# Two-layer trunk: gated MLP, RG-LRU recurrence and feed-forward blocks

A Trainium2 kernel in raw Bass, and a series of changes to it. Each change is traced through the code, then its result is given.

The kernel runs a gated-MLP layer and an RG-LRU layer, each followed by a feed-forward block, over `TT` tokens held transposed in `xT`. Weights stream by DMA into four `stage` slots; the scalar engine copies each unit to `whi` (`split_hi`, counted by `hi_ready`), and the vector engine writes the remainder to `wlo` (`split_lo`, counted by `lo_ready`). The tensor engine multiplies high and low parts into PSUM banks and counts units in `unit_done`; the vector and scalar engines empty bank pairs and count that in `pair_free`. Each norm sums squares into `acc`, turns them into per-token sums (`token_sums`), roots and reciprocals, and spreads the result over partitions in `BC` and `rb`. Each engine runs its own instruction stream, and hand-placed semaphore counts order the streams against one another.

## The inputs

The reference program's inputs, by name, type and shape:

~~~text
x_prompt: float32 [1, 512, 1024]
x_sample: float32 [8, 8, 1024]
state_conv: float32 [1, 8, 3, 1024]
state_h: float32 [1, 8, 1024]
norm_gains: float32 [2, 4, 1024]
gm_w_in: float32 [1, 1024, 6144]
gm_b_in: float32 [1, 6144]
gm_ln_g: float32 [1, 3072]
gm_ln_b: float32 [1, 3072]
gm_w_s: float32 [1, 8, 128, 128]
gm_b_s: float32 [1, 8, 128]
gm_w_out: float32 [1, 3072, 1024]
rg_w_in: float32 [1, 1024, 2048]
rg_conv_w: float32 [1, 4, 1024]
rg_conv_b: float32 [1, 1024]
rg_w_a: float32 [1, 8, 128, 128]
rg_b_a: float32 [1, 8, 128]
rg_w_x: float32 [1, 8, 128, 128]
rg_b_x: float32 [1, 8, 128]
rg_lambda: float32 [1, 1024]
rg_w_out: float32 [1, 1024, 1024]
ffn_w_in: float32 [2, 1024, 5632]
ffn_w_out: float32 [2, 2816, 1024]
~~~

## The kernel

This version passes the check below. Parts that the changes do not touch are left out, as marked.

~~~python
from contextlib import ExitStack
import concourse.bass as bass
from concourse import mybir
F32 = mybir.dt.float32
F32R = mybir.dt.float32r
ALU = mybir.AluOpType
ACT = mybir.ActivationFunctionType
P = 128
EPS = 1e-6
BANK = 512
def plan(D, DG, DFF):
    counts = [("V", DG // 384 * 4), ("U", DG // P), ("GO", 2 * (DG // 256)), ("FI0", 2 * DFF // P),
              ("FO0", 2 * 12), ("RI", 2 * D // P), ("RO", 2 * (D // 256)), ("FI1", 2 * DFF // P),
              ("FO1", 2 * 12)]
    base, slots = {}, []
    for name, n in counts:
        base[name] = len(slots)
        for j in range(n):
            slots.append(j % 3 if name == "U" else len(slots) % 4)
    base["END"] = len(slots)
    return base, slots
def trunk_kernel(nc, x_prompt, x_sample, state_conv, state_h, norm_gains,
# ... lines 23 to 26 left out
    _, T, D = x_prompt.shape
    NB, NS, _ = x_sample.shape
    TS = NB * NS
    TT = T + TS
    HT = TT // 2
    KD = D // P
    DG = gm_w_out.shape[1]
    DFF = ffn_w_out.shape[1]
    GRP = gm_w_s.shape[1]
    GW = DG // GRP
    FG = GW // P
    KF = DFF // P
    CW = rg_conv_w.shape[1]
    NC = T // P
    NT = NC + 1
    assert TS == 64 and D == 1024 and GW == 384 and KF == 22 and CW == 4
    base, slot_of = plan(D, DG, DFF)
    def slot(n):
        return slot_of[n]
    def slot_free(n):
        return n - 2 if base["U"] <= n < base["GO"] + 3 else n - 3
    def landings(n):
        return sum(s == slot_of[n] for s in slot_of[:n + 1])
    with ExitStack() as ctx:
        def sb(name, shape, dt=F32):
            return ctx.enter_context(nc.sbuf_tensor(name, shape, dt))
        def sem(name):
            return ctx.enter_context(nc.semaphore(name))
# ... lines 55 to 57 left out
        GSLOT = FG * TT
        ZW = NT * GW
# ... lines 60 to 89 left out
        ps = ctx.enter_context(nc.psum_tensor("ps", [P, 8, BANK], F32))
        wideA = wide[:, :]
        psf = ps[:, :, :].rearrange("p b n -> p (b n)")
        def TOK(q):
            return ps[:, 0, HT:HT + NT] if q % 2 else ps[:, 7, HT:HT + NT]
        BC = psf[:, 6 * BANK:6 * BANK + TT]
        diag = tmp[:, :, :].rearrange("p a n -> p (a n)")[:, 0:NT * P]
        def bc3(ap2, n):
            return ap2.unsqueeze(2).to_broadcast([ap2.shape[0], ap2.shape[1], n])
        def halves(ap2):
            return ap2.rearrange("p (h n) -> p h n", h=2)
        def pair(m, lo=0, hi=HT):
            return ps[:, 2 * m:2 * m + 2, lo:hi]
        def wtile(k):
            return wideA[:, bass.ds(k * TT, TT)]
        def yt(k):
            return yb[:, bass.ds(k * TT, TT)]
        def z(g, t):
            rows = P if t < NC else TS
            return wide[0:rows, bass.ds(g * ZW + (GSLOT + t * GW), GW)]
# ... lines 110 to 118 left out
        XB = T + CW - 1 + NB * (NS + CW - 1)
        XBP = T + CW - 1
# ... lines 121 to 124 left out
        def xb_p(h, k, n=T):
            return wide[:, h * XB + k:h * XB + k + n]
        def xb_s(h):
            return wide[:, h * XB + XBP:(h + 1) * XB].rearrange("p (b t) -> p b t", b=NB)
        def xbt(h):
            return wide[:, h * XB:h * XB + TT]
        def xc(h):
            return wide[:, XC0 + h * TT:XC0 + (h + 1) * TT]
        def gate(h):
            return wide[:, GATE0 + h * TT:GATE0 + (h + 1) * TT]
        def wg(mat, h):
            return wide[:, WG0 + (mat * KD + h) * P:WG0 + (mat * KD + h + 1) * P]
        def gain(layer, i, k):
            c = (layer * 4 + i) * KD + k
            return par[:, c:c + 1]
# ... lines 140 to 160 left out
        blk_landed = sem("wsblk_landed")
        consts = sem("consts_ready")
        par1_turned, par1_ready = sem("par1_turned"), sem("par1_ready")
        par2_turned, par2_ready = sem("par2_turned"), sem("par2_ready")
# ... lines 165 to 168 left out
        rtok_ready = sem("rtok_ready")
        bc_done, rb_ready = sem("bc_done"), sem("rb_ready")
        v_tile_done, z_evicted, z_act = sem("v_tile_done"), sem("z_evicted"), sem("z_activated")
        z_stats, var_ready, lnstd_ready, ln_ready = sem("z_stats"), sem("var_ready"), sem("lnstd_ready"), sem("lnr_ready")
# ... lines 173 to 197 left out
        for name, add in (("U", (GRP, GRP, GRP, DG // P)), ("GO", (2,) * 4), ("FI0", (KF // 2,) * 4),
                          ("FO0", (2,) * 4), ("RI", (8,) * 4), ("RO", (2,) * 4), ("FI1", (KF // 2,) * 4),
                          ("FO1", (2,) * 4)):
            free0[name] = list(count)
            count = [a + b for a, b in zip(count, add)]
        free0["END"] = list(count)
        NORM = {"V": 0, "GO": 1, "FI0": 2, "FO0": 3, "RI": 4, "RO": 5, "FI1": 6, "FO1": 7}
        pair3_used = {1: free0["FI0"][3], 3: free0["RI"][3], 5: free0["FI1"][3], 7: free0["END"][3]}
        HSET = {"V": 0, "FI0": 1, "RI": 2, "FI1": 3}
        USED = {"GO": 0, "FO0": 1, "RO": 2, "FO1": 3}
        AB = {"GO": 0, "FO0": 24, "RO": 48, "FO1": 56}
        KO = {"GO": DG // P, "FO0": KF, "RO": KD, "FO1": KF}
# ... lines 210 to 214 left out
        OUT_BANK = [0, 1, 2, 3, 6, 4, 5, 7, 0, 1]
        def out_by_act(b):
            return b < NT or b % 2 == 1
        def out_tile(b):
            hf, c = divmod(b, NT)
            return xin[c][:, hf * 4 * P:(hf + 1) * 4 * P]
        def out_bank(b):
            return ps[0:P if b % NT < NC else TS, OUT_BANK[b], :]
        block = ctx.enter_context(nc.Block())
        @block.sync
        def _(sp):
# ... lines 226 to 230 left out
            def rows(w, r0, nk, c0, width):
                return w[r0:r0 + nk * P, bass.ds(c0, width)].rearrange("(k p) c -> p k c", p=P)
# ... lines 233 to 264 left out
            def out_phase(name, w):
                units = out_units(name)
                first, per = base[name], len(units)
                with sp.Fori(0, 2) as i:
                    c0 = sp.snap(i * (4 * P))
                    seen = [sp.snap(i * per + slot_free(first + j)) for j in range(per)]
                    for j, (k, nk) in enumerate(units):
                        sp.wait_ge(lo_ready, seen[j])
                        sp.dma_start(stage[:, slot(first + j), 0:nk * 4 * P].rearrange("p (k c) -> p k c", c=4 * P),
                                     rows(w, k * P, nk, c0, 4 * P)).then_inc(landed[slot(first + j)], 16)
            def ffn_col(i, c):
                return i * (2 * P) + (c * P if c < 2 else DFF + (c - 2) * P)
# ... lines 277 to 287 left out
            in_phase(base["FI1"], ffn_w_in[1], ffn_col, KF // 2, 4)
            out_phase("FO1", ffn_w_out[1])
            sp.wait_ge(so_copied, 1)
            st = wide[0:36, NT * D:(NT + 1) * D]
# ... lines 292 to 305 left out
        def _(pe):
            def mm(out, w, x, start, stop):
                return pe.matmul(out, w, x, start=start, stop=stop)
# ... lines 309 to 316 left out
            def token_sums(q):
                for c in range(NT):
                    if c in (0, 2):
                        pe.wait_ge(sq_added, 8 * q + (7 if c == 0 else 8))
                    last = mm(TOK(q)[:, c:c + 1], acc[:, c * P:(c + 1) * P], ones[:, 0:1], True, True)
                last.then_inc(tok_done, 1)
            def spread(q):
# ... lines 324 to 327 left out
                mm(BC[:, T:TT], ones[0:TS, :], diag[0:TS, T:TT], True, True).then_inc(bc_done, 1)
            pe.wait_ge(consts, 3)
            pe.wait_ge(par1_landed, 32)
            pe.transpose(ps[:, 0, 0:88], praw1, ident[0:88, 0:88]).then_inc(par1_turned, 1)
            pe.wait_ge(xs_landed, 16)
            for k in range(KD):
                last = pe.transpose(ps[:, 7, k * TS:(k + 1) * TS], xin[NC][:, k * P:(k + 1) * P], ident[0:TS, 0:TS])
            last.then_inc(x_turned, 1)
            pe.wait_ge(x_landed, 16 * NC)
            def turn_x(k):
                if k >= 2:
                    pe.wait_ge(x_ready, k)
                for c in range(NC):
                    last = pe.transpose(ps[:, 5 + k % 2, c * P:(c + 1) * P], xin[c][:, k * P:(k + 1) * P], ident[:, :])
                last.then_inc(x_turned, 1)
            turn_x(0)
            turn_x(1)
            def v_group(g, first, i=0):
                for j in range(4):
                    n = 4 * g + j
                    pe.wait_ge(lo_ready, i * 4 + (n + 1))
                    for kk in range(2):
                        k = 2 * j + kk
                        if first:
                            if k + 2 < KD:
                                turn_x(k + 2)
                            pe.wait_ge(h_lo, k + 1)
                        wh = whi[:, slot(n), kk * GW:(kk + 1) * GW]
                        wl = wlo[:, slot(n), kk * GW:(kk + 1) * GW]
                        for t in range(NT):
                            if k == KD - 1 and first and t == 1:
                                token_sums(0)
                            if k == 0 and first and t == 0:
                                pe.wait_ge(par1_ready, 1)
                            if k == 0 and not first:
                                pe.wait_ge(z_evicted, i * NT + (NT * (g - 1) + t + 1))
                            r = P if t < NC else TS
                            o = ps[0:r, t, 0:GW]
                            c = slice(t * P, t * P + r)
                            mm(o, hh[:, k, c], wh, k == 0, False)
                            mm(o, hl[:, k, c], wh, False, False)
                            last = mm(o, hh[:, k, c], wl, False, k == KD - 1)
                            if k == KD - 1 and t < NC:
                                last.then_inc(v_tile_done, 1)
                    last.then_inc(unit_done, 1)
            v_group(0, True)
            v_group(1, False)
            spread(0)
            pe.wait_ge(ws_masked, 1)
            for g in range(GRP):
                at = 4 * BANK + BANK + g * P if g < 4 else 6 * BANK + g * P - 4 * P
                if g == 4:
                    pe.wait_ge(rb_ready, 1)
                last = pe.transpose(psf[:, at:at + P], wraw[:, g, :], ident[:, :])
                if g == 3:
# ... lines 383 to 400 left out
            def u_body(i, first=False, last_body=False):
                for c in range(6):
                    n = base["U"] + c
                    m = c % 3
                    pe.wait_ge(lo_ready, i * 6 + (n + 1))
                    if first and c < 3:
                        pe.wait_ge(z_evicted, NT * (GRP - 1) + min(2 * c + 2, NT))
                    else:
                        pe.wait_ge(pair_free[m], i * 2 + (c // 3))
                    for k in range(KD):
                        at = three(m, whi[:, slot(n), k * P:(k + 1) * P], wlo[:, slot(n), k * P:(k + 1) * P],
                                   k, k == 0, k == KD - 1)
                        if last_body and c == 5 and k % 2 and k < KD - 1:
                            at.then_inc(h_pair_used, 1)
                    at.then_inc(unit_done, 1)
                    if first and c < 2:
                        continue
                    if c % 3 == 2:
                        pe.wait_ge(ln_done, i * (2 * NT) + (c // 3 + 1) * NT)
                    gshift, f = divmod(c - 2, 3)
                    if first and c == 2:
                        pe.wait_ge(blk_landed, 16 * NB)
                        pe.wait_ge(rb_ready, 1)
                    mix(i * 6 + (c - 2), f, gshift % 2, i * 2 + gshift)
            u_body(0, first=True)
# ... lines 426 to 430 left out
            def out_phase(name):
                units = out_units(name)
                first, per = base[name], len(units)
                with pe.Fori(0, 2) as i:
                    def part(j, kk, m):
                        k, at = units[j][0] + kk, kk * 4 * P + m * P
                        return three(m, whi[:, slot(first + j), at:at + P], wlo[:, slot(first + j), at:at + P],
                                     2 * (j % 4) + kk, k == 0, k == KO[name] - 1)
                    for j in range(per - 2):
                        pe.wait_ge(lo_ready, i * per + (first + j + 1))
                        pe.wait_ge(a_lo, i * per + (AB[name] + j + 1))
                        for kk in range(units[j][1]):
                            for m in range(4):
                                if j == 0 and kk == 0:
                                    pe.wait_ge(pair_free[m], i + free0[name][m])
                                last = part(j, kk, m)
                        last.then_inc(unit_done, 1)
                    pe.wait_ge(lo_ready, i * per + (first + per))
                    pe.wait_ge(a_lo, i * per + (AB[name] + per))
                    for m in range(4):
                        for j in (per - 2, per - 1):
                            for kk in range(units[j][1]):
                                last = part(j, kk, m)
                            if m == 3:
                                last.then_inc(unit_done, 1)
                        if m < 3:
                            last.then_inc(y_tile_done, 1)
                token_sums(NORM[name])
                spread(NORM[name])
            def first_tiles(name):
                n, q, h0 = base[name], NORM[name], KD * HSET[name]
                def part(m, k):
                    return three(m, whi[:, slot(n + m), k * P:(k + 1) * P], wlo[:, slot(n + m), k * P:(k + 1) * P],
                                 k, k == 0, k == KD - 1)
# ... lines 465 to 487 left out
                spread(q)
                pe.wait_ge(rb_ready, q + 1)
                tile_unit(n + 3, 3, free0[name][3], last_unit=False)
            def tile_unit(n, m, freed, last_unit, i=0, per=0):
                pe.wait_ge(lo_ready, i * per + (n + 1))
                pe.wait_ge(pair_free[m], freed)
                for k in range(KD):
                    last = three(m, whi[:, slot(n), k * P:(k + 1) * P], wlo[:, slot(n), k * P:(k + 1) * P],
                                 k, k == 0, k == KD - 1)
                    if last_unit and k % 2 and k < KD - 1:
                        last.then_inc(h_pair_used, 1)
                last.then_inc(unit_done, 1)
            def ffn_in(name):
                first_tiles(name)
                nb = KF // 2
                with pe.Fori(1, nb - 1) as i:
                    for c in range(4):
                        tile_unit(base[name] + c, c, i + free0[name][c], False, i, 4)
                for c in range(4):
                    tile_unit(base[name] + 4 * (nb - 1) + c, c, nb - 1 + free0[name][c], c == 3)
# ... lines 508 to 523 left out
                    last.then_inc(gates_done, 1)
                    e += 1
            for u in range(9, 16):
                tile_unit(base["RI"] + u, e % 4, f0[e % 4] + e // 4, u == 15)
                e += 1
            out_phase("RO")
            ffn_in("FI1")
            out_phase("FO1")
            for k in range(KD):
                last = pe.transpose(ps[0:36, 4 + k // 4, (k % 4) * P:(k % 4 + 1) * P], sout[:, k, :], ident[:, :])
            last.then_inc(so_turned, 1)
            for k in range(KD):
                pe.wait_ge(x_last[k % 2], k // 2 + 1)
                if k == 4:
                    pe.wait_ge(so_copied, 1)
                    pe.wait_ge(out_act, 2)
                for c in range(NT):
                    r = P if c < NC else TS
                    if k == 0 and c == NC:
                        pe.wait_ge(rb_ready, NORM["FO1"] + 1)
                    last = pe.transpose(out_bank(c + NT * (k // 4))[:, (k % 4) * P:(k % 4 + 1) * P],
                                        xT[:, k, c * P:c * P + r], ident[:, :])
                    if k % 4 == 3:
                        last.then_inc(out_turned, 1)
        @block.scalar
        def _(act):
            def split_hi(n, width=1024, i=0, per=0):
                s = slot(n)
                turns = {0: 0, 4: 1, 6: 2}[per]
                act.wait_ge(landed[s], i * (16 * turns) + 16 * landings(n))
                if n >= 4:
                    act.wait_ge(unit_done, i * per + slot_free(n))
                act.activation(whi[:, s, 0:width], stage[:, s, 0:width], ACT.Copy).then_inc(hi_ready, 1)
            def width_of(n):
                for name in ("FO0", "FO1"):
                    if base[name] <= n < base[name] + 24 and (n - base[name]) % 12 >= 10:
                        return 512
                return 1024
            def std_of(q):
                act.wait_ge(tok_done, q + 1)
                act.activation(std[:, :], TOK(q), ACT.Sqrt, scale=1.0 / D, bias=epsc[:, 0:1]).then_inc(std_ready, 1)
            def rb_of(q):
                act.wait_ge(bc_done, q + 1)
                if q % 2:
                    act.wait_ge(t_ready, KD * (q // 2) + 1)
                act.activation(rb[:, :], BC, ACT.Copy).then_inc(rb_ready, 1)
            def square(q, r, src):
                if r >= 4:
# ... lines 572 to 578 left out
            def h_tile(q, k, layer, i):
                act.activation(hh[:, k, :], xT[:, k, :], ACT.Copy, scale=gain(layer, i, k)).then_inc(h_hi, 1)
                square(q, k, lambda lo, hi: halves(xT[:, k, :])[:, lo:hi, :])
            def source(name, k, nk):
                if name == "RO":
                    return wide[:, GATE0 + k * TT:GATE0 + (k + nk) * TT]
                return wide[:, k * TT:(k + nk) * TT]
            def wide_hi(name, s):
                units = out_units(name)
                j = s % len(units)
                k, nk = units[j]
                act.wait_ge({"GO": gated, "RO": rg_gated}.get(name, ffn_gated),
                            k + nk + (KF if name == "FO1" else 0))
                if s < 3:
                    act.wait_ge(h_pair_used, 3 * USED[name] + s + 1)
                else:
                    act.wait_ge(unit_done, base[name] + max(s - 3, 0))
                at = 2 * (j % 4)
                act.activation(hh[:, at:at + nk, :].rearrange("p k n -> p (k n)"), source(name, k, nk),
                               ACT.Copy).then_inc(a_hi, 1)
            act.wait_ge(par1_turned, 1)
            act.activation(par[:, 0:88], ps[:, 0, 0:88], ACT.Copy).then_inc(par1_ready, 1)
            split_hi(0, 2 * GW)
            split_hi(1, 2 * GW)
            act.wait_ge(par1_ready, 1)
            act.wait_ge(consts, 3)
            act.activation(std_early[:, :], epsc[:, :], ACT.Sqrt)
            for k in range(KD):
                act.wait_ge(x_ready, k + 2)
                h_tile(0, k, 0, 0)
                if k in (2, 4):
                    split_hi(1 + k // 2, 2 * GW)
            std_of(0)
            def v_gelu(g, i=0):
                for t in range(NT):
                    act.wait_ge(z_evicted, i * NT + (NT * g + t + 1))
                    zt = z(i + g, t)
                    act.activation(zt, zt, ACT.Gelu_apprx_tanh).then_inc(z_act, 1)
            def v_group(g, i=0, last=False):
                for j in range(4):
                    split_hi(4 * g + j + 2, 1024 if last and j >= 2 else 2 * GW, i, 0 if last or g < 3 else 4)
                v_gelu(g, i)
            split_hi(4, 2 * GW)
            split_hi(5, 2 * GW)
            v_gelu(0)
            v_group(1)
            rb_of(0)
            for half in range(2):
                act.wait_ge(ws_turned, half + 1)
                act.activation(wsT[:, 4 * half:4 * half + 4, :].rearrange("p g t -> p (g t)"),
                               ps[:, 5 + half, :], ACT.Copy).then_inc(ws_ready, 1)
# ... lines 630 to 638 left out
            act.wait_ge(var_ready, 1)
            act.activation(lnr[:, 0:NC], mv[:, 0:NC, 1], ACT.Sqrt, bias=epsc[:, 0:1])
            act.activation(lnr[0:TS, NC:NT], mv[0:TS, NC, 1:2], ACT.Sqrt, bias=epsc[0:TS, 0:1]).then_inc(lnstd_ready, 1)
            def u_body(i, last=False):
                for c in range(6):
                    m = c % 3
                    split_hi(base["U"] + c + 2, 1024, i, 6)
                    if last and c == 5:
                        wide_hi("GO", 0)
                        wide_hi("GO", 1)
# ... lines 649 to 654 left out
            def out_phase(name):
                units = out_units(name)
                per, q = len(units), NORM[name]
                for s in range(2 * per):
                    n = base[name] + s
                    if n + 2 < base["END"]:
                        split_hi(n + 2, width_of(n + 2))
                    if s + 2 < 2 * per:
                        wide_hi(name, s + 2)
                    if s % per == per - 1:
                        G = s // per
                        if name == "GO" and G == 0:
                            for b in range(2):
                                act.wait_ge(v_stored[b], 16 * (GRP // 2))
                        for m in range(4):
                            if m < 3:
                                act.wait_ge(y_tile_done, 6 * USED[name] + 3 * G + m + 1)
                            else:
                                if G:
                                    act.activation(std_early[:, :], epsc[:, :], ACT.Sqrt)
                                act.wait_ge(unit_done, n + 1)
                            square(q, 4 * G + m, lambda lo, hi: ps[:, 2 * m + lo:2 * m + hi, 0:HT])
                            act.activation(halves(yt(4 * G + m)), pair(m), ACT.Copy).then_inc(pair_free[m], 1)
                std_of(q)
                if base[name] + 2 * per < base["END"]:
                    split_hi(base[name] + 2 * per + 2)
                rb_of(q)
            def first_tiles(name, layer, i):
                q, n = NORM[name], base[name]
                for k in range(KD):
                    if k == 0:
# ... lines 686 to 689 left out
                std_of(q)
                split_hi(n + 3)
                rb_of(q)
            def silu(name, i, c):
                act.wait_ge(pair_free[c], i + (free0[name][c] + 1))
                w = wtile(i * 2 + c)
                act.activation(w, w, ACT.Silu).then_inc(f_act, 1)
            def ffn_in(name, layer, out):
                first_tiles(name, layer, 2)
                n, nb = base[name], KF // 2
                silu(name, 0, 0)
                silu(name, 0, 1)
                split_hi(n + 4)
                split_hi(n + 5)
                with act.Fori(1, nb - 1) as i:
                    for c in range(4):
                        split_hi(n + c + 2, 1024, i, 4)
                        if c < 2:
                            silu(name, i, c)
                for c in range(4):
                    split_hi(n + 4 * (nb - 1) + c + 2)
                    if c < 2:
                        silu(name, nb - 1, c)
                wide_hi(out, 0)
                wide_hi(out, 1)
# ... lines 715 to 717 left out
            first_tiles("RI", 1, 0)
            n0, f0 = base["RI"], free0["RI"]
            def y_gelu(v, e):
                act.wait_ge(pair_free[e % 4], f0[e % 4] + e // 4 + 1)
                act.activation(gate(v), tmp[:, v % 3, :], ACT.Gelu_apprx_tanh).then_inc(y_act, 1)
            for u in range(2, 9):
                split_hi(n0 + u + 2)
            y_gelu(0, 8)
            act.wait_ge(hb_ready, 1)
            act.wait_ge(sp_ready, 1)
            for h in range(KD):
                e = 9 + h
                act.wait_ge(gates_done, h + 1)
                act.activation(halves(yt(h)), pair(e % 4), ACT.Tanh, scale=0.5, bias=hba[:, h:h + 1])\
                   .then_inc(pair_free[e % 4], 1)
            for h in range(KD):
                e = 9 + KD + h
                act.wait_ge(gates_done, KD + h + 1)
                act.wait_ge(tails, h + 1)
                act.activation(halves(xbt(h)), pair(e % 4), ACT.Tanh, scale=0.5, bias=hbx[:, h:h + 1])\
                   .then_inc(pair_free[e % 4], 1)
            for h in range(KD):
                act.wait_ge(p1_ready, h + 1)
                act.wait_ge(pair_free[(9 + h) % 4], f0[(9 + h) % 4] + (9 + h) // 4 + 1)
                act.activation(xc(h), yt(h), ACT.Tanh, scale=sp2[:, h:h + 1], bias=sp2[:, h:h + 1]).then_inc(t2_ready, 1)
                act.activation(yt(h), yt(h), ACT.Exp, scale=spm4[:, h:h + 1], bias=spm4[:, h:h + 1]).then_inc(a_ready, 1)
                if h % 4 == 3:
                    split_hi(n0 + 11 + h // 4)
            for h in range(KD):
                act.wait_ge(t2_ready, h + 1)
                act.activation(xc(h), xc(h), ACT.Sqrt, scale=0.25).then_inc(sqrt_ready, 1)
            for v in range(1, KD):
                if v == KD - 1:
                    wide_hi("RO", 0)
                    wide_hi("RO", 1)
                y_gelu(v, 24 + v)
                if v < KD - 2:
                    split_hi(n0 + 12 + v)
            out_phase("RO")
            ffn_in("FI1", 1, "FO1")
            out_phase("FO1")
            act.wait_ge(so_turned, 1)
            act.activation(wide[0:36, NT * D:(NT + 1) * D], psf[0:36, 4 * BANK:6 * BANK], ACT.Copy).then_inc(so_copied, 1)
            for b in range(2 * NT):
                if out_by_act(b):
                    act.wait_ge(out_turned, b + 1)
                    act.activation(out_tile(b), out_bank(b), ACT.Copy).then_inc(out_act, 1)
        @block.vector
        def _(dve):
            def split_lo(n, width=1024, i=0, per=0):
                s = slot(n)
                dve.wait_ge(hi_ready, i * per + (n + 1))
                dve.tensor_tensor(wlo[:, s, 0:width], stage[:, s, 0:width], whi[:, s, 0:width].bitcast(F32),
                                  ALU.subtract).then_inc(lo_ready, 1)
            def width_of(n):
                for name in ("FO0", "FO1"):
                    if base[name] <= n < base[name] + 24 and (n - base[name]) % 12 >= 10:
                        return 512
                return 1024
            def add_squares(q, r):
                if r == 0:
                    return
                if r >= 2:
                    dve.wait_ge(sq_added, 8 * q + r - 1)
                parts = [(0, TT)] if r < KD - 1 else [(0, HT), (HT, TT)]
                for j, (lo, hi) in enumerate(parts):
                    dve.wait_ge(sq_ready, 9 * q + r + j + 1)
                    dve.tensor_tensor(acc[:, lo:hi], acc[:, lo:hi], tmp[:, r % 3, lo:hi], ALU.add).then_inc(sq_added, 1)
            def diag_of(q):
                dve.wait_ge(std_ready, q + 1)
                dve.reciprocal(rtok[:, :], std[:, :]).then_inc(rtok_ready, 1)
                dve.wait_ge(rtok_ready, q + 1)
                dve.tensor_tensor(diag.rearrange("p (c t) -> p c t", c=NT),
                                  ident[:, :].unsqueeze(1).to_broadcast([P, NT, P]),
                                  bc3(rtok[:, :], P), ALU.mult).then_inc(diag_ready, 1)
            def h_low(k, q, layer, i):
                dve.wait_ge(h_hi, KD * (q // 2) + k + 1)
                dve.scalar_tensor_tensor(hl[:, k, :], xT[:, k, :], gain(layer, i, k), hh[:, k, :].bitcast(F32),
                                         ALU.mult, ALU.subtract).then_inc(h_lo, 1)
            def wide_lo(name, s):
                units = out_units(name)
                j = s % len(units)
                k, nk = units[j]
                at = 2 * (j % 4)
                src0 = (GATE0 if name == "RO" else 0) + k * TT
                dve.wait_ge(a_hi, AB[name] + s + 1)
                dve.tensor_tensor(hl[:, at:at + nk, :].rearrange("p k n -> p (k n)"), wide[:, src0:src0 + nk * TT],
                                  hh[:, at:at + nk, :].rearrange("p k n -> p (k n)").bitcast(F32),
                                  ALU.subtract).then_inc(a_lo, 1)
            dve.memset(acc[:, TT:NT * P], 0.0)
            dve.wait_ge(x_turned, 1)
            dve.tensor_copy(xT[:, :, T:TT], ps[:, 7, :].rearrange("p (k n) -> p k n", k=KD)).then_inc(x_ready, 1)
            def x_tile(k):
                dve.wait_ge(x_turned, k + 2)
                dve.tensor_copy(xT[:, k, 0:T], ps[:, 5 + k % 2, :]).then_inc(x_ready, 1)
            x_tile(0)
            dve.wait_ge(par1_ready, 1)
            for k in range(KD):
                if k + 1 < KD:
                    x_tile(k + 1)
                if k < 2:
                    split_lo(k, 2 * GW)
                h_low(k, 0, 0, 0)
                add_squares(0, k)
                if k in (2, 4):
                    split_lo(1 + k // 2, 2 * GW)
            diag_of(0)
            def v_evict(g, i=0):
                for t in range(NT):
                    if t < NC:
                        dve.wait_ge(v_tile_done, i * NC + (NC * g + t + 1))
                    else:
                        dve.wait_ge(unit_done, i * 4 + (4 * g + 4))
                    r = P if t < NC else TS
                    dve.scalar_tensor_tensor(z(i + g, t), ps[0:r, t, 0:GW], rtok[0:r, t:t + 1],
                                             brow[0:r, bass.ds(i * GW + g * GW, GW)], ALU.mult, ALU.add)\
                       .then_inc(z_evicted, 1)
            def v_stats(g, i=0):
                for t in range(NT):
                    r = P if t < NC else TS
                    dve.wait_ge(z_act, i * NT + (NT * g + t + 1))
                    dve.bn_stats(stats[0:r, t, bass.ds(i + g, 1), :].rearrange("p a s -> p (a s)"), z(i + g, t))\
                       .then_inc(z_stats, 1)
            def v_group(g, i=0, last=False):
                for j in range(4):
                    split_lo(4 * g + j + 2, 1024 if last and j >= 2 else 2 * GW, i, 0 if last or g < 3 else 4)
                    if j == 1:
                        v_stats(g - 1, i)
                v_evict(g, i)
            def softplus():
# ... lines 848 to 850 left out
                def step(ins):
                    ins.then_inc(sp_chain, 1)
                    n[0] += 1
                    dve.wait_ge(sp_chain, n[0])
# ... lines 855 to 870 left out
                dve.tensor_scalar(hbx[:, :], par[:, BX0:BX0 + KD], 0.5, None, ALU.mult).then_inc(hb_ready, 1)
            split_lo(4, 2 * GW)
            split_lo(5, 2 * GW)
            dve.wait_ge(brow_landed, 16)
            v_evict(0)
# ... lines 876 to 914 left out
            def times_rb(out, m):
                return dve.tensor_tensor(halves(out), pair(m), halves(rb[:, :]), ALU.mult)
            def u_body(i, first=False, last=False):
                for c in range(6):
                    n = base["U"] + c
                    split_lo(n + 2, 1024, i, 6)
                    if c % 3 == 0:
                        layer_norm(c // 3, i, first)
                    if last and c == 5:
                        wide_lo("GO", 0)
                        wide_lo("GO", 1)
                    dve.wait_ge(unit_done, i * 6 + (n + 1))
                    if not (first and c < 3):
                        dve.wait_ge(gated, i * 6 + (c - 2))
                    times_rb(tmp[:, c % 3, :], c % 3).then_inc(pair_free[c % 3], 1)
                    if not (first and c < 2):
                        mix_evict(i * 6 + (c - 2), i * 6 + (c - 2), i * 2 + (c - 2) // 3)
            dve.wait_ge(rb_ready, 1)
            dve.wait_ge(bs_landed, 16)
            u_body(0, first=True)
# ... lines 935 to 939 left out
            def out_phase(name):
                per, q = len(out_units(name)), NORM[name]
                for s in range(2 * per):
                    n = base[name] + s
                    if n + 2 < base["END"]:
                        split_lo(n + 2, width_of(n + 2))
                    if s + 2 < 2 * per:
                        wide_lo(name, s + 2)
                    if s % per == per - 1:
                        for m in range(4):
                            add_squares(q, 4 * (s // per) + m)
                diag_of(q)
                if base[name] + 2 * per < base["END"]:
                    split_lo(base[name] + 2 * per + 2)
            def normed(q, k, layer, i, last=False):
                if k < 2:
                    dve.wait_ge(rb_ready if k else bc_done, q + 1)
                dve.scalar_tensor_tensor(yt(k), yt(k), gain(layer, i, k), rb[:, :] if k else BC, ALU.mult, ALU.mult)\
                   .then_inc(t_ready, 1)
                if k == 0 or last and k % 2 == 0:
                    dve.wait_ge(t_ready, KD * (q // 2) + k + 1)
                    dve.tensor_tensor(xT[:, k, :], xT[:, k, :], yt(k), ALU.add).then_inc(x_last[0] if last else x0_ready, 1)
            def first_tiles(name, post, layer, i):
                q, n = NORM[name], base[name]
                normed(q - 1, 0, *post)
                for k in range(KD):
# ... lines 966 to 969 left out
                diag_of(q)
                split_lo(n + 3)
                dve.wait_ge(rb_ready, q + 1)
            def ffn_evict(name, i, c, gated0, first=False):
                n = base[name] + c
# ... lines 975 to 981 left out
            def ffn_in(name, post, layer, out):
                first_tiles(name, post, layer, 2)
                n, nb, g0 = base[name], KF // 2, KF * layer
                for c in range(4):
                    if c >= 2:
                        split_lo(n + c + 2)
                    ffn_evict(name, 0, c, g0, first=True)
                with dve.Fori(1, nb - 1) as i:
                    for c in range(4):
                        split_lo(n + c + 2, 1024, i, 4)
                        ffn_evict(name, i, c, g0)
                for c in range(4):
                    split_lo(n + 4 * (nb - 1) + c + 2)
                    if c == 3:
                        wide_lo(out, 0)
                        wide_lo(out, 1)
                    ffn_evict(name, nb - 1, c, g0)
# ... lines 999 to 1001 left out
            first_tiles("RI", (0, 3), 1, 0)
            n0, f0 = base["RI"], free0["RI"]
            def conv(u):
                dve.wait_ge(tap0, u + 1)
# ... lines 1006 to 1016 left out
            def head(h):
                dve.wait_ge(a_ready, h + 1)
                dve.wait_ge(p1s_ready, h + 1)
                dve.scalar_tensor_tensor(xbt(h), yt(h), 1.0, xbt(h), ALU.add, ALU.mult).then_inc(b_ready, 1)
            def scan(h):
                dve.wait_ge(seq_ready, h + 1)
                dve.tensor_tensor_scan(xc(h), yt(h), xbt(h), 0.0, ALU.mult, ALU.add).then_inc(scanned, 1)
            def y_evict(v, e):
                dve.wait_ge(unit_done, n0 + 8 + v + 1)
                if v >= 3:
                    dve.wait_ge(y_act, v - 2)
                times_rb(tmp[:, v % 3, :], e % 4).then_inc(pair_free[e % 4], 1)
            dve.wait_ge(pads_ready, 1)
            for u in range(KD):
                if u >= 2:
                    split_lo(n0 + u + 2)
                if u:
                    conv(u - 1)
                dve.wait_ge(unit_done, n0 + u + 1)
                m, s0 = u % 4, T - HT
                dve.tensor_tensor(xb_p(u, CW - 1, HT), ps[:, 2 * m, 0:HT], rb[:, 0:HT], ALU.mult)
                dve.tensor_tensor(xb_p(u, CW - 1 + HT, s0), ps[:, 2 * m + 1, 0:s0], rb[:, HT:T], ALU.mult)
                dve.tensor_tensor(xb_s(u)[:, :, CW - 1:], ps[:, 2 * m + 1, s0:HT].rearrange("p (b t) -> p b t", b=NB),
                                  rb[:, T:TT].rearrange("p (b t) -> p b t", b=NB), ALU.mult).then_inc(pair_free[m], 1)
            split_lo(n0 + KD + 2)
            conv(KD - 1)
            y_evict(0, 8)
            for h in range(KD):
                e = 9 + KD + h
                dve.wait_ge(pair_free[e % 4], f0[e % 4] + e // 4 + 1)
                dve.scalar_tensor_tensor(xbt(h), xbt(h), 1.0, xc(h), ALU.add, ALU.mult).then_inc(p1_ready, 1)
            split_lo(n0 + 11)
            split_lo(n0 + 12)
            for v in range(1, KD):
                if v == KD - 1:
                    head(KD - 2)
                    wide_lo("RO", 0)
                    wide_lo("RO", 1)
                y_evict(v, 24 + v)
                if v < KD - 1:
                    head(v - 1)
                if v >= 2:
                    scan(v - 2)
                if v < KD - 2:
                    split_lo(n0 + 12 + v)
            head(KD - 1)
            scan(KD - 2)
            scan(KD - 1)
            out_phase("RO")
            ffn_in("FI1", (1, 1), 1, "FO1")
            out_phase("FO1")
            for k in range(KD):
                normed(NORM["FO1"], k, 1, 3, last=True)
            for b in range(2 * NT):
                if not out_by_act(b):
                    dve.wait_ge(out_turned, b + 1)
                    dve.tensor_copy(out_tile(b), out_bank(b)).then_inc(out_dve, 1)
        @block.gpsimd
        def _(pool):
            pool.memset(ident[:, :], 0.0).then_inc(consts, 1)
            pool.wait_ge(consts, 1)
            pool.affine_select(out=ident[:, :], in_=ident[:, :], compare_op=ALU.not_equal, fill=1.0,
                               base=0, pattern=[[-1, P]], channel_multiplier=1).then_inc(consts, 1)
            pool.memset(epsc[:, :], EPS)
            pool.memset(ones[:, :], 1.0).then_inc(consts, 1)
            pool.memset(wsblk[:, :, :], 0.0)
            pool.wait_ge(ws_landed, 16)
            pool.affine_select(out=wraw, in_=wraw, compare_op=ALU.is_ge, fill=0.0,
                               base=0, pattern=[[0, GRP], [-1, P]], channel_multiplier=1).then_inc(ws_masked, 1)
            def ln_rows(b, g):
                for j, v in enumerate((gm_ln_g, gm_ln_b)):
                    pool.dma_start(lnrow[b][:, j * GW:(j + 1) * GW],
                                   v[0, bass.ds(g * GW, GW)].partition_broadcast(P)).then_inc(lnrow_landed[b], 16)
# ... lines 1090 to 1113 left out
            def residual(n):
                for k in range(1, KD):
                    pool.wait_ge(t_ready, KD * n + k + 1)
                    pool.tensor_tensor(xT[:, k, :], xT[:, k, :], yt(k), ALU.add).then_inc(res_ready, 1)
# ... lines 1118 to 1145 left out
            def with_root(h):
                pool.wait_ge(sqrt_ready, h + 1)
                pool.tensor_tensor(xbt(h), xbt(h), xc(h), ALU.mult).then_inc(p1s_ready, 1)
# ... lines 1149 to 1175 left out
_INS = ["x_prompt", "x_sample", "state_conv", "state_h", "norm_gains",
# ... lines 1177 to 1179 left out
def kernel(**inputs):
# ... lines 1181 to 1185 left out
    B, T, D = shape["x_prompt"]
    NBS, TSS, _ = shape["x_sample"]
    L, _, W, _ = shape["state_conv"]
# ... lines 1189 to 1192 left out
    for name in _INS:
        a = _np.ascontiguousarray(inputs[name])
        arrays[f"in_{name}_dram"] = a
        args.append(nc.dram_tensor(f"in_{name}_dram", a.shape, _mybir.dt.from_np(a.dtype), kind="ExternalInput").ap())
    for i, s in enumerate(outs):
        args.append(nc.dram_tensor(f"out_{i}_dram", s, _mybir.dt.float32, kind="ExternalOutput").ap())
# ... lines 1199 to 1202 left out
~~~

## The check

Each version is built for the chip and then run in the instruction-level simulator with its race detector on. The run must end, and the outputs must be finite and agree with the reference within bounds. A version can fail by a data race (a PSUM bank conflict among them), a semaphore race, a deadlock, NaN or inf, wrong values, a read of memory that it has not written, or a refusal by the build. The simulator fills memory that was never written with NaN and refuses most reads of bytes that still belong to an earlier tile.

## Change 1, to the kernel above

~~~diff
--- before.py
+++ after.py
@@ -601,8 +601,6 @@
             split_hi(0, 2 * GW)
             split_hi(1, 2 * GW)
             act.wait_ge(par1_ready, 1)
-            act.wait_ge(consts, 3)
-            act.activation(std_early[:, :], epsc[:, :], ACT.Sqrt)
             for k in range(KD):
                 act.wait_ge(x_ready, k + 2)
                 h_tile(0, k, 0, 0)
~~~

The change removes, from the scalar engine's start, the wait on `consts` and the early Sqrt activation from `epsc` into `std_early`. Two things are to be checked: whether every later scalar read of `epsc`, first in `std_of(0)`, is still ordered after the gpsimd memset through other semaphores, and whether no instruction depends on the value that this early activation left in `std_early`.

`pool.memset(epsc[:, :], EPS)` carries no increment; the next pool instruction, the memset of `ones`, brings `consts` to 3. The Trainium skill (GPSIMD Engine Reference) states that a core starts an instruction after its share of the previous one, and that an instruction completes when all eight cores are done, so `consts` at 3 covers `epsc`. The tensor engine passes `pe.wait_ge(consts, 3)` before the transpose that increments `par1_turned`, and the scalar stream opens with `act.wait_ge(par1_turned, 1)`. `std_of(0)` and both `lnr` roots stand behind it, so their reads are ordered.

The removed activation has no `then_inc`, so no count changes. The norm uses `std`: `std_of` writes it from `TOK(q)`, and `dve.reciprocal(rtok[:, :], std[:, :])` waits for `std_ready`. The call in `out_phase` computes `std_early` again from `epsc`. The early call also brought in the Sqrt table, but the Trainium skill (ScalarE: Activation LUTs) states that the back end puts a load before every activation that needs one. `std_of(0)` therefore computes the same root.

Verdict: it passes the check.

Result: the version passed the check.

## Change 2, on top of change 1

~~~diff
--- before.py
+++ after.py
@@ -355,7 +355,7 @@
                         wh = whi[:, slot(n), kk * GW:(kk + 1) * GW]
                         wl = wlo[:, slot(n), kk * GW:(kk + 1) * GW]
                         for t in range(NT):
-                            if k == KD - 1 and first and t == 1:
+                            if k == KD - 1 and first and t == 3:
                                 token_sums(0)
                             if k == 0 and first and t == 0:
                                 pe.wait_ge(par1_ready, 1)
@@ -539,8 +539,6 @@
                     pe.wait_ge(out_act, 2)
                 for c in range(NT):
                     r = P if c < NC else TS
-                    if k == 0 and c == NC:
-                        pe.wait_ge(rb_ready, NORM["FO1"] + 1)
                     last = pe.transpose(out_bank(c + NT * (k // 4))[:, (k % 4) * P:(k % 4 + 1) * P],
                                         xT[:, k, c * P:c * P + r], ident[:, :])
                     if k % 4 == 3:
@@ -606,6 +604,7 @@
                 h_tile(0, k, 0, 0)
                 if k in (2, 4):
                     split_hi(1 + k // 2, 2 * GW)
+            act.wait_ge(consts, 3)
             std_of(0)
             def v_gelu(g, i=0):
                 for t in range(NT):
@@ -739,12 +738,14 @@
                 act.wait_ge(pair_free[(9 + h) % 4], f0[(9 + h) % 4] + (9 + h) // 4 + 1)
                 act.activation(xc(h), yt(h), ACT.Tanh, scale=sp2[:, h:h + 1], bias=sp2[:, h:h + 1]).then_inc(t2_ready, 1)
                 act.activation(yt(h), yt(h), ACT.Exp, scale=spm4[:, h:h + 1], bias=spm4[:, h:h + 1]).then_inc(a_ready, 1)
-                if h % 4 == 3:
-                    split_hi(n0 + 11 + h // 4)
+                if h == 3:
+                    split_hi(n0 + 8 + 1 + 2)
             for h in range(KD):
                 act.wait_ge(t2_ready, h + 1)
                 act.activation(xc(h), xc(h), ACT.Sqrt, scale=0.25).then_inc(sqrt_ready, 1)
             for v in range(1, KD):
+                if v > 1:
+                    split_hi(n0 + 8 + v + 2)
                 if v == KD - 1:
                     wide_hi("RO", 0)
                     wide_hi("RO", 1)
~~~

The change moves `token_sums(0)` to tile 3, drops a tensor-engine `rb_ready` wait before the output transposes, adds a scalar `consts` wait, and reschedules `split_hi` calls around the `y_gelu` loop. Two things are to be checked: whether `split_hi` takes each RI unit once, in the order `hi_ready` counts, and whether `rb_of`'s read of `BC` finishes before transposes write bank 6.

Ahead of the `y_gelu` loop the scalar engine splits `n0 + 11` at `h == 3`; the call at `h == 7` that took `n0 + 12` is gone, so `hi_ready` stands at `n0 + 12`. Its next split stands behind `y_gelu(1, 25)`, which waits for `pair_free[1]` at `f0[1] + 7`. RI uses pair 1 at e = 1, 5, 9, 13, 17, 21 and 25, so the seventh increment is the vector engine's `y_evict(1, 25)`. But the vector engine still has `split_lo(n0 + 12)` before its loop, waiting for `hi_ready` at `n0 + 13`. Each engine waits for what stands behind the other's wait, and both stop. The kept calls would also take `n0 + 13` before `n0 + 12`, and `n0 + 13` to `n0 + 17` twice, but only past this point.

`BC` covers bank 6, and `OUT_BANK[4]` is 6. The k = 0 transpose there stands behind `x_last[0]`, which `normed` raises after `bc_done`, reading `BC` directly. `rb_of(7)`'s read is left unordered: a race at the program's end, which the deadlock keeps from being reached.

Verdict: it deadlocks.

Result: the version deadlocked.

~~~text
DeadlockException: Deadlock detected!
simulate(): machine quiescent with 16 timeline(s) still parked — deadlock:
  core 0 I-10446: parked on SemWait { wait: SyncWait { sync_type: semaphore, id: 180, ant_name: Some("b_ready"), wait_mode: sem_ge_imm, wait_value: Some(1), wait_reg: None }, receive_overhead_ns: 35 }
  core 0 I-10448: parked on DeviceAcquire { device: Engine { engine: Pool, component: WAIT_STAGE }, role: OTHER, parts: DeviceParts { mask: 65535, mode: 0 } }
  core 0 I-10450: parked on DeviceAcquire { device: Engine { engine: Pool, component: WAIT_STAGE }, role: OTHER, parts: DeviceParts { mask: 65535, mode: 0 } }
  core 0 I-10452: parked on DeviceAcquire { device: Engine { engine: Pool, component: WAIT_STAGE }, role: OTHER, parts: DeviceParts { mask: 65535, mode: 0 } }
[cut]
~~~

## Change 3, on top of change 1

~~~diff
--- before.py
+++ after.py
@@ -349,13 +349,13 @@
                     for kk in range(2):
                         k = 2 * j + kk
                         if first:
-                            if k + 2 < KD:
-                                turn_x(k + 2)
+                            if k and k + 1 < KD:
+                                turn_x(k + 1)
                             pe.wait_ge(h_lo, k + 1)
                         wh = whi[:, slot(n), kk * GW:(kk + 1) * GW]
                         wl = wlo[:, slot(n), kk * GW:(kk + 1) * GW]
                         for t in range(NT):
-                            if k == KD - 1 and first and t == 1:
+                            if k == KD - 1 and first and t == 3:
                                 token_sums(0)
                             if k == 0 and first and t == 0:
                                 pe.wait_ge(par1_ready, 1)
@@ -606,6 +606,7 @@
                 h_tile(0, k, 0, 0)
                 if k in (2, 4):
                     split_hi(1 + k // 2, 2 * GW)
+            act.wait_ge(consts, 3)
             std_of(0)
             def v_gelu(g, i=0):
                 for t in range(NT):
@@ -739,18 +740,18 @@
                 act.wait_ge(pair_free[(9 + h) % 4], f0[(9 + h) % 4] + (9 + h) // 4 + 1)
                 act.activation(xc(h), yt(h), ACT.Tanh, scale=sp2[:, h:h + 1], bias=sp2[:, h:h + 1]).then_inc(t2_ready, 1)
                 act.activation(yt(h), yt(h), ACT.Exp, scale=spm4[:, h:h + 1], bias=spm4[:, h:h + 1]).then_inc(a_ready, 1)
-                if h % 4 == 3:
-                    split_hi(n0 + 11 + h // 4)
+                if h == 3:
+                    split_hi(n0 + 8 + 1 + 2)
             for h in range(KD):
                 act.wait_ge(t2_ready, h + 1)
                 act.activation(xc(h), xc(h), ACT.Sqrt, scale=0.25).then_inc(sqrt_ready, 1)
             for v in range(1, KD):
+                if v > 1:
+                    split_hi(n0 + 8 + v + 2)
                 if v == KD - 1:
                     wide_hi("RO", 0)
                     wide_hi("RO", 1)
                 y_gelu(v, 24 + v)
-                if v < KD - 2:
-                    split_hi(n0 + 12 + v)
             out_phase("RO")
             ffn_in("FI1", 1, "FO1")
             out_phase("FO1")
@@ -1043,9 +1044,8 @@
                 e = 9 + KD + h
                 dve.wait_ge(pair_free[e % 4], f0[e % 4] + e // 4 + 1)
                 dve.scalar_tensor_tensor(xbt(h), xbt(h), 1.0, xc(h), ALU.add, ALU.mult).then_inc(p1_ready, 1)
-            split_lo(n0 + 11)
-            split_lo(n0 + 12)
             for v in range(1, KD):
+                split_lo(n0 + 8 + v + 2)
                 if v == KD - 1:
                     head(KD - 2)
                     wide_lo("RO", 0)
@@ -1055,8 +1055,6 @@
                     head(v - 1)
                 if v >= 2:
                     scan(v - 2)
-                if v < KD - 2:
-                    split_lo(n0 + 12 + v)
             head(KD - 1)
             scan(KD - 2)
             scan(KD - 1)
~~~

The change issues `turn_x` later in `v_group`, moves `token_sums(0)` to tile 3, adds a scalar `consts` wait, and respaces the late RI `split_hi` and `split_lo` calls. Two things are to be checked: whether each `turn_x` is issued before any tensor-engine wait that depends on its `x_tile`, and whether both split sequences take every RI unit once, in matching order, without a circular wait.

`turn_x(0)` and `turn_x(1)` precede the loop; steps 1 to 6 issue `turn_x(k + 1)` before `pe.wait_ge(h_lo, k + 1)`. On the vector engine `h_low(k)` follows `x_tile(k + 1)`, so that wait needs turns up to k + 1, all issued. The `lo_ready` waits come at k = 0, 2, 4, 6, ahead of their step's turn. Units 0 to 3 are split behind `x_tile` 1, 2, 3 and 5, and by those points turns up to 1, 2, 4 and 6 are issued. Every wait is covered.

The scalar engine takes `n0 + 11` at `h == 3`, then `n0 + 10 + v` for v = 2 to 7; the vector engine takes `n0 + 10 + v` for v = 1 to 7. Both run 11 to 17 once, ascending. For v of 2 or more, `split_lo` waits for a `split_hi` behind `y_gelu(v - 1)`, whose pair `y_evict(v - 1)` freed one iteration earlier. That `split_hi` needs tensor units only through `n0 + 6 + v`. `y_evict(v)` needs unit `n0 + 8 + v`, whose low part was split two iterations earlier, or before the loop for v = 1 and 2. Every dependence points backward.

Verdict: it passes the check.

Result: the version passed the check.

## Change 4, on top of change 3

~~~diff
--- before.py
+++ after.py
@@ -604,8 +604,9 @@
             for k in range(KD):
                 act.wait_ge(x_ready, k + 2)
                 h_tile(0, k, 0, 0)
-                if k in (2, 4):
-                    split_hi(1 + k // 2, 2 * GW)
+                if k == 4:
+                    split_hi(2, 2 * GW)
+            split_hi(3, 2 * GW)
             act.wait_ge(consts, 3)
             std_of(0)
             def v_gelu(g, i=0):
@@ -818,8 +819,9 @@
                     split_lo(k, 2 * GW)
                 h_low(k, 0, 0, 0)
                 add_squares(0, k)
-                if k in (2, 4):
-                    split_lo(1 + k // 2, 2 * GW)
+                if k == 4:
+                    split_lo(2, 2 * GW)
+            split_lo(3, 2 * GW)
             diag_of(0)
             def v_evict(g, i=0):
                 for t in range(NT):
~~~

The change moves the scalar and vector splits of unit 2 to step 4 of the opening loop and those of unit 3 to after it. Two things are to be checked: whether `hi_ready` still counts units in the order `split_lo` expects, and whether `v_group`'s `lo_ready` waits for units 2 and 3 can be met with only the `turn_x` calls issued before them.

The scalar engine splits units 0 and 1 before its loop, 2 at k = 4, 3 after the loop, then 4 and 5. The vector engine splits 0 and 1 in iterations 0 and 1, 2 in iteration 4, 3 after the loop, then 4 and 5. Both streams run in ascending order, so `hi_ready` still names the unit that `split_lo` expects.

On the tensor engine the `lo_ready` wait of unit j stands ahead of step k = 2j, and that step's `turn_x(k + 1)` comes after it. Unit 2's wait, for `lo_ready` at 3, therefore precedes `turn_x(5)`. Turns 0 to 4 plus the sample turn leave `x_turned` at 6. The vector engine's iteration 4 begins with `x_tile(5)`, which waits for `x_turned` at 7; `split_lo(2)` comes later in that iteration. The tensor engine waits for `split_lo(2)`, and the vector engine waits for `turn_x(5)`, which stands behind that wait. Neither moves. Unit 3 holds the same kind of circle: `split_lo(3)` follows `x_tile(7)`, while `turn_x(7)` stands behind the wait for unit 3. It would be met only later, at step 6.

Verdict: it deadlocks.

Result: the version deadlocked.

~~~text
DeadlockException: Deadlock detected!
simulate(): machine quiescent with 15 timeline(s) still parked — deadlock:
  Core 0: DVE waits for PE, PE waits for DVE.
  The program has branches, so an instruction said to be still to come may never run.
  Core 0: DVE is stuck at I-8295 (TensorCopy, kernel.py:812): x_turned (Sem134) is 6 and must be >= 7.
~~~

## Change 5, on top of change 3

~~~diff
--- before.py
+++ after.py
@@ -355,7 +355,7 @@
                         wh = whi[:, slot(n), kk * GW:(kk + 1) * GW]
                         wl = wlo[:, slot(n), kk * GW:(kk + 1) * GW]
                         for t in range(NT):
-                            if k == KD - 1 and first and t == 3:
+                            if k == KD - 1 and first and t == 1:
                                 token_sums(0)
                             if k == 0 and first and t == 0:
                                 pe.wait_ge(par1_ready, 1)
~~~

The change makes the tensor engine issue `token_sums(0)` before tile 1 instead of tile 3 in the last step of the first `v_group`. Two things are to be checked: whether the `sq_added` counts it waits for can be reached without the matmuls now issued after it, and whether its writes to `TOK(0)` in bank 7 stay clear of other accesses and of open accumulation groups.

`add_squares(0, r)` gives one `sq_added` increment for each r from 1 to 6 and two for r = 7, eight in all. `token_sums(0)` waits for 7 at c = 0, and for 8 at c = 2, whose columns 256 to 383 cross `HT` = 288. The last adds follow `h_low(7)`, which the tensor engine has already awaited as `h_lo` at 8 in this step, and need the squares from `h_tile(7)`, issued before `std_of(0)`. `v_evict(0)`, which needs tiles 1 to 4, comes after `diag_of(0)` on the vector engine. The counts are reached without the matmuls now issued later.

`TOK(0)` is `ps[:, 7, HT:HT + NT]`, bank 7. Its earlier content, the sample transposes, was copied out at the first `x_ready` increment, and `turn_x(2)` already waited for 2. The `v_group` accumulators use banks 0 to 4; tiles 1 to 4 are still open when the sums are issued. The Trainium skill (PSUM — Partial Sum Buffer) states that a starting matmul clears written bits only in its own bank, so those groups keep theirs. The five sums go to separate columns and accumulate nothing.

Verdict: it passes the check.

Result: the version passed the check.
